# Turning the gathered expert rows on the tensor engine in float32r, with a float32r copy of the identity

A Trainium2 kernel in raw Bass, reviewed for correctness before it was run.

## The reference

~~~python
import math
import jax, jax.numpy as jnp
from jax import lax
import numpy as np
D_MODEL = 1024
BATCH = 1
SEQ = 256
DEPTH = 1
DEC_BATCH = 1
DEC_SEQ = 512
PAST_LEN = 128
GLA_HEADS = 4
GLA_DK = 64
GLA_DV = 128
GLA_GATE_RANK = 16
GLA_TAU = 16.0
GLA_CHUNK = 64
DIFF_HEADS = 4
DIFF_DH = 64
DIFF_DV = 2 * DIFF_DH
Q_BLOCK = 128
ROPE_THETA = 10000.0
N_EXPERTS = 16
EC_FACTOR = 2
D_EXPERT = 2 * D_MODEL
RMS_EPS = 1e-6
GLA_QK = GLA_HEADS * GLA_DK
GLA_V = GLA_HEADS * GLA_DV
DIFF_QK = DIFF_HEADS * 2 * DIFF_DH
DIFF_V = DIFF_HEADS * DIFF_DV
MIX_WIDTH = GLA_V + DIFF_V
IN_SIZES = (GLA_QK, GLA_QK, GLA_V, GLA_V, GLA_GATE_RANK, GLA_GATE_RANK, DIFF_QK, DIFF_QK, DIFF_V)
IN_WIDTH = sum(IN_SIZES)
kernel_name = "hymba_gla_diffattn_ec_moe_encoder"
def rms_norm(x, gain):
    xf = x.astype(jnp.float32)
    y = xf * lax.rsqrt(jnp.mean(xf * xf, axis=-1, keepdims=True) + RMS_EPS)
    return y * gain.astype(jnp.float32)
def lambda_init(layer):
    return 0.8 - 0.6 * math.exp(-0.3 * layer)
def apply_rope(x):
    T, dh = x.shape[1], x.shape[-1]
    inv_freq = jnp.power(ROPE_THETA, -jnp.arange(0, dh, 2, dtype=jnp.float32) / dh)
    ang = jnp.arange(T, dtype=jnp.float32)[:, None] * inv_freq[None, :]
    cos = jnp.cos(ang)[None, :, None, None, :]
    sin = jnp.sin(ang)[None, :, None, None, :]
    x1, x2 = x[..., : dh // 2], x[..., dh // 2:]
    return jnp.concatenate([x1 * cos - x2 * sin, x2 * cos + x1 * sin], axis=-1)
def gla_chunked(q, k, v, log_a, strict):
    B, T, H, DK = q.shape
    DV = v.shape[-1]
    C = GLA_CHUNK
    N = T // C
    def blk(t):
        return t.reshape(B, N, C, H, t.shape[-1]).transpose(0, 3, 1, 2, 4).astype(jnp.float32)
    q, k, v, log_a = blk(q), blk(k), blk(v), blk(log_a)
    b = jnp.cumsum(log_a, axis=3)
    b_mid = b[:, :, :, C // 2 - 1: C // 2, :]
    b_last = b[:, :, :, C - 1: C, :]
    scores = jnp.einsum('bhncd,bhnsd->bhncs', q * jnp.exp(b - b_mid), k * jnp.exp(b_mid - b))
    idx = jnp.arange(C)
    mask = (idx[:, None] > idx[None, :]) if strict else (idx[:, None] >= idx[None, :])
    scores = jnp.where(mask, scores, 0.0)
    o_intra = jnp.einsum('bhncs,bhnse->bhnce', scores, v)
    u = jnp.einsum('bhncd,bhnce->nbhde', k * jnp.exp(b_last - b), v)
    decay = jnp.exp(b_last[:, :, :, 0, :]).transpose(2, 0, 1, 3)
    def step(s, inp):
        d, du = inp
        return d[..., None] * s + du, s
    s0 = jnp.zeros((B, H, DK, DV), jnp.float32)
    _, s_prev = lax.scan(step, s0, (decay, u))
    o_inter = jnp.einsum('bhncd,nbhde->bhnce', q * jnp.exp(b), s_prev)
    o = o_intra + o_inter
    return o.transpose(0, 2, 3, 1, 4).reshape(B, T, H, DV)
def gla_mixer(q, k, v, og, lr_f, lr_b, wg_f, bg_f, wg_b, bg_b, norm_g):
    B, T, _ = q.shape
    q = q.reshape(B, T, GLA_HEADS, GLA_DK).astype(jnp.float32) * (GLA_DK ** -0.5)
    k = k.reshape(B, T, GLA_HEADS, GLA_DK)
    v = v.reshape(B, T, GLA_HEADS, GLA_DV)
    z_f = (lr_f @ wg_f).astype(jnp.float32) + bg_f.astype(jnp.float32)
    z_b = (lr_b @ wg_b).astype(jnp.float32) + bg_b.astype(jnp.float32)
    la_f = (jax.nn.log_sigmoid(z_f) / GLA_TAU).reshape(B, T, GLA_HEADS, GLA_DK)
    la_b = (jax.nn.log_sigmoid(z_b) / GLA_TAU).reshape(B, T, GLA_HEADS, GLA_DK)
    o_f = gla_chunked(q, k, v, la_f, False)
    fl = lambda t: jnp.flip(t, axis=1)
    o_b = fl(gla_chunked(fl(q), fl(k), fl(v), fl(la_b), True))
    o = rms_norm(o_f + o_b, norm_g).reshape(B, T, GLA_V)
    return o * jax.nn.silu(og.astype(jnp.float32))
def diff_attention(q, k, v, qn_g, kn_g, lq1, lk1, lq2, lk2, norm_g, lam_init):
    B, T, _ = q.shape
    q = q.reshape(B, T, DIFF_HEADS, 2, DIFF_DH)
    k = k.reshape(B, T, DIFF_HEADS, 2, DIFF_DH)
    v = v.reshape(B, T, DIFF_HEADS, DIFF_DV).astype(jnp.float32)
    q = apply_rope(rms_norm(q, qn_g)) * (DIFF_DH ** -0.5)
    k = apply_rope(rms_norm(k, kn_g))
    f32 = jnp.float32
    lam = (jnp.exp(jnp.sum(lq1.astype(f32) * lk1.astype(f32)))
           - jnp.exp(jnp.sum(lq2.astype(f32) * lk2.astype(f32))) + lam_init)
    nb = T // Q_BLOCK
    qb = q.reshape(B, nb, Q_BLOCK, DIFF_HEADS, 2, DIFF_DH).transpose(1, 0, 2, 3, 4, 5)
    def block(qblk):
        s = jnp.einsum('bqhmd,bkhmd->bhmqk', qblk, k)
        p = jax.nn.softmax(s, axis=-1)
        w = p[:, :, 0] - lam * p[:, :, 1]
        return jnp.einsum('bhqk,bkhe->bqhe', w, v)
    o = lax.map(block, qb)
    o = o.transpose(1, 0, 2, 3, 4).reshape(B, T, DIFF_HEADS, DIFF_DV)
    o = rms_norm(o, norm_g) * (1.0 - lam_init)
    return o.reshape(B, T, DIFF_V)
def expert_choice_ffn(h, w_router, w_gate, w_up, w_down):
    B, T, D = h.shape
    n = B * T
    cap = max(1, EC_FACTOR * n // N_EXPERTS)
    xt = h.reshape(n, D)
    aff = jax.nn.softmax((xt @ w_router).astype(jnp.float32), axis=-1)
    gates, idx = lax.top_k(aff.T, cap)
    xe = xt[idx]
    a = jnp.einsum('ecd,edf->ecf', xe, w_gate)
    u = jnp.einsum('ecd,edf->ecf', xe, w_up)
    ye = jnp.einsum('ecf,efd->ecd', jax.nn.silu(a) * u, w_down).astype(jnp.float32)
    ye = ye * gates[..., None]
    out = jnp.zeros((n, D), jnp.float32).at[idx.reshape(-1)].add(ye.reshape(-1, D))
    return out.reshape(B, T, D)
def encoder_layer(x, layer, norm1_g, w_in, gla_wg_f, gla_bg_f, gla_wg_b, gla_bg_b, gla_norm_g,
                  qk_norm_q, qk_norm_k, lambda_q1, lambda_k1, lambda_q2, lambda_k2, diff_norm_g,
                  w_out, norm2_g, w_router, w_gate, w_up, w_down):
    dt = x.dtype
    h = rms_norm(x, norm1_g).astype(dt)
    proj = h @ w_in
    offs = [int(o) for o in np.cumsum(IN_SIZES)[:-1]]
    gq, gk, gv, gog, glr_f, glr_b, dq, dk, dv = jnp.split(proj, offs, axis=-1)
    a = gla_mixer(gq, gk, gv, gog, glr_f, glr_b, gla_wg_f, gla_bg_f, gla_wg_b, gla_bg_b, gla_norm_g)
    d = diff_attention(dq, dk, dv, qk_norm_q, qk_norm_k, lambda_q1, lambda_k1, lambda_q2,
                       lambda_k2, diff_norm_g, lambda_init(layer))
    mix = jnp.concatenate([a, d], axis=-1).astype(dt)
    x = x + (mix @ w_out).astype(dt)
    h2 = rms_norm(x, norm2_g).astype(dt)
    x = x + expert_choice_ffn(h2, w_router, w_gate, w_up, w_down).astype(dt)
    return x
def setup_inputs(seed: int = 0) -> dict:
    key = jax.random.key(seed)
    ks = jax.random.split(key, 24)
    f32 = jnp.float32
    nrm = lambda k, shape, scale: jax.random.normal(k, shape, f32) * scale
    gain = lambda k, n: 1.0 + 0.01 * jax.random.normal(k, (DEPTH, n), f32)
    return {
        "x_prompt": jax.random.normal(ks[0], (BATCH, SEQ, D_MODEL), f32),
        "x_sample": jax.random.normal(ks[1], (DEC_BATCH, DEC_SEQ, D_MODEL), f32),
        "norm1_g": gain(ks[2], D_MODEL),
        "w_in": nrm(ks[3], (DEPTH, D_MODEL, IN_WIDTH), D_MODEL ** -0.5),
        "gla_wg_f": nrm(ks[4], (DEPTH, GLA_GATE_RANK, GLA_QK), GLA_GATE_RANK ** -0.5),
        "gla_bg_f": nrm(ks[5], (DEPTH, GLA_QK), 0.1),
        "gla_wg_b": nrm(ks[6], (DEPTH, GLA_GATE_RANK, GLA_QK), GLA_GATE_RANK ** -0.5),
        "gla_bg_b": nrm(ks[7], (DEPTH, GLA_QK), 0.1),
        "gla_norm_g": gain(ks[8], GLA_DV),
        "qk_norm_q": gain(ks[9], DIFF_DH),
        "qk_norm_k": gain(ks[10], DIFF_DH),
        "lambda_q1": nrm(ks[11], (DEPTH, DIFF_DH), 0.1),
        "lambda_k1": nrm(ks[12], (DEPTH, DIFF_DH), 0.1),
        "lambda_q2": nrm(ks[13], (DEPTH, DIFF_DH), 0.1),
        "lambda_k2": nrm(ks[14], (DEPTH, DIFF_DH), 0.1),
        "diff_norm_g": gain(ks[15], DIFF_DV),
        "w_out": nrm(ks[16], (DEPTH, MIX_WIDTH, D_MODEL), MIX_WIDTH ** -0.5),
        "norm2_g": gain(ks[17], D_MODEL),
        "w_router": nrm(ks[18], (DEPTH, D_MODEL, N_EXPERTS), D_MODEL ** -0.5),
        "w_gate": nrm(ks[19], (DEPTH, N_EXPERTS, D_MODEL, D_EXPERT), D_MODEL ** -0.5),
        "w_up": nrm(ks[20], (DEPTH, N_EXPERTS, D_MODEL, D_EXPERT), D_MODEL ** -0.5),
        "w_down": nrm(ks[21], (DEPTH, N_EXPERTS, D_EXPERT, D_MODEL), D_EXPERT ** -0.5),
    }
def reference(x_prompt, x_sample, norm1_g, w_in, gla_wg_f, gla_bg_f, gla_wg_b, gla_bg_b,
              gla_norm_g, qk_norm_q, qk_norm_k, lambda_q1, lambda_k1, lambda_q2, lambda_k2,
              diff_norm_g, w_out, norm2_g, w_router, w_gate, w_up, w_down):
    y_prompt = x_prompt
    y_sample = x_sample
    for l in range(DEPTH):
        lw = (norm1_g[l], w_in[l], gla_wg_f[l], gla_bg_f[l], gla_wg_b[l], gla_bg_b[l],
              gla_norm_g[l], qk_norm_q[l], qk_norm_k[l], lambda_q1[l], lambda_k1[l],
              lambda_q2[l], lambda_k2[l], diff_norm_g[l], w_out[l], norm2_g[l],
              w_router[l], w_gate[l], w_up[l], w_down[l])
        y_prompt = encoder_layer(y_prompt, l, *lw)
        y_sample = encoder_layer(y_sample, l, *lw)
    return (y_prompt, y_sample)
_drawn_inputs = setup_inputs
def setup_inputs(seed=0):
    import zlib
    import numpy as np
    out = dict(_drawn_inputs(seed))
    spreads = {}
    factors = {'norm1_g': 3.751,
     'gla_bg_f': 3.957,
     'gla_bg_b': 3.818,
     'gla_norm_g': 28.106,
     'qk_norm_q': 5.307,
     'qk_norm_k': 6.133,
     'lambda_k2': 2.758,
     'diff_norm_g': 97.638,
     'norm2_g': 17.052}
    for name, (base, spread) in spreads.items():
        noise = np.random.default_rng([zlib.crc32(name.encode()), seed]).standard_normal(out[name].shape)
        drawn = base * np.exp(spread * noise) if base else spread * noise
        out[name] = __import__('jax').numpy.asarray(drawn.astype(out[name].dtype))
    for name, factor in factors.items():
        out[name] = (out[name] * factor).astype(out[name].dtype)
    return out
~~~

## The kernel before

This version passed the check below.

Parts that the change does not touch are left out, as marked.

~~~python
from contextlib import ExitStack
import numpy as np
import concourse.bass as bass
from concourse import mybir
from concourse.alu_op_type import AluOpType as ALU
ACT = mybir.ActivationFunctionType
F32 = mybir.dt.float32
F32R = mybir.dt.float32r
U32 = mybir.dt.uint32
AX_X = mybir.AxisListType.X
P = 128
D = 1024
KD = D // P
T_PROMPT, T_SAMPLE = 256, 512
TOK = T_PROMPT + T_SAMPLE
NT = TOK // P
GROUPS = ((0, 2), (2, 4))
HEADS = 4
DK, DV = 64, 128
RANK = 16
CHUNK = 64
NCH = TOK // CHUNK
SL = 512
C_QK, C_V, C_OG, C_LR = 0, 512, 1024, 1536
C_DQ, C_DK, C_DV = 1568, 2080, 2592
SLICES = (C_QK, C_V, C_DQ, C_OG, C_DK, C_DV)
FIRST = 2
BODY = 4 * NT
FILL = {1: ("unit", 4, 0), 3: ("unit", 5, 0),
# ... lines 30 to 33 left out
FILL = {i: [x] for i, x in FILL.items()}
# ... lines 35 to 37 left out
STEP = {x: i for i, xs in FILL.items() for x in xs}
HALF_LOWS = {9: (0,), 10: (1,), 11: (2,), 12: (3,), 16: (4,), 17: (5,), 18: (6,), 20: (7,)}
EPS = 1e-6
TAU = 16.0
LAM_INIT = 0.2
NE = 16
FE = 2 * D
CAP_P, CAP_S = 2 * T_PROMPT // NE, 2 * T_SAMPLE // NE
CAP = CAP_P + CAP_S
FS = 512
NS = FE // FS
FC = FS // P
NQ = NE * NS
RAW = 8
CONV = 4
AHEAD = 3
TW = 2048
def rotary(i):
    if not 0 <= i < BODY or (i // NT) % 2:
        return None
    return i // NT // 2 * NT + i % NT
def tile_plan():
# ... lines 60 to 65 left out
    for i in range(BODY):
        h, t = i // NT, i % NT
        plan.append(("tok" if rotary(i) is None else "dqk", FIRST + h, t))
        if rotary(i - 2) is not None:
            plan.append(("rope", 0, rotary(i - 2)))
        if t == 1 and h + 1 < HEADS:
            plan += [("gate", h + 1, 0), ("gate", h + 1, 1)]
    return plan
# ... lines 74 to 93 left out
def build(nc, a, y_prompt, y_sample, h2_dram):
    ctx = ExitStack()
    with ctx:
        def sb(name, shape, dt=F32):
            return ctx.enter_context(nc.sbuf_tensor(name, shape, dt))
        def sem(name):
            return ctx.enter_context(nc.semaphore(name))
        ps = ctx.enter_context(nc.psum_tensor("ps", [P, 8, 512], F32))
# ... lines 102 to 121 left out
        Q = at("Q", 65536, [P, HEADS, TOK])
        K = at("K", 77824, [P, HEADS, TOK])
        V = at("V", 90112, [P, NT, SL])
        VD = at("VD", 77824, [P, NT, SL])
        QT = at("QT", 114688, [P, HEADS, TOK])
        KT = at("KT", 126976, [P, HEADS, TOK])
        OA = at("OA", 65536, [P, HEADS, NT, DV])
        OG = at("OG", 102400, [P, NT, SL])
        OD = at("OD", 90112, [P, NT, SL])
# ... lines 131 to 133 left out
        X = at("X", 139264, [P, NT, D])
# ... lines 135 to 156 left out
        gnorm2 = at("gnorm2", 212992, [P, D])
        gcol = at("gcol", 211328, [P, KD])
        wg = at("wg", 212992, [4 * RANK, HEADS, P])
        lrT = at("lrT", 215040, [4 * RANK, TOK])
        aff = at("aff", 215040, [96, 2 * P])
        pmask = at("pmask", 218112, [P, 2, P], U32)
        ogc = at("ogc", 219136, [P, 2])
        wr = at("wr", 212480, [P, KD, NE])
        ident = at("ident", 220160, [P, P])
        scanm = at("scanm", 220672, [P, TOK])
        st = at("st", 223744, [P, 192])
        bg = at("bg", 224512, [P, HEADS])
        nlam = at("nlam", 224544, [P, 4])
        bmid = at("bmid", 224576, [P, NCH])
        blast = at("blast", 224640, [P, NCH])
        decay = at("decay", 224704, [P, NCH])
        eps = at("eps", 224768, [P, 1])
        Ys = [at(f"Ys{j}", 163840 + 4096 * j, [P, D]) for j in range(2)]
        Yp = [at(f"Yp{j}", 172032 + 4096 * j, [P, D]) for j in range(2)]
        gTh = [at("gTh0", 180224, [P, FC, P], F32R), at("gTh1", 186368, [P, FC, P], F32R)]
        gTl = [at("gTl0", 182272, [P, FC, P], F32R), at("gTl1", 200704, [P, FC, P], F32R)]
        hid = at("hid", 184320, [P, FS])
        XTh = [at("XTh0", 131072, [P, KD, P], F32R), at("XTh1", 192512, [P, KD, P], F32R)]
        XTl = [at("XTl0", 135168, [P, KD, P], F32R), at("XTl1", 196608, [P, KD, P], F32R)]
        XE = at("XE", 188416, [P, D])
        tabf = at("tabf", 208896, [P, 4 * CAP])
        GR = 96
        topv = tabf[0:GR, 0:CAP_S]
        topi = tabf[0:GR, 64:64 + CAP_S].bitcast(U32)
        valr = tabf[0:GR, 128:128 + CAP]
        idxr = tabf[0:GR, 224:224 + CAP]
        gidx = tabf[:, 320:320 + NE].bitcast(U32)
        sidx = tabf[:, 336:336 + NE].bitcast(U32)
        pidx = tabf[:, 352:352 + NE].bitcast(U32)
        gate = tabf[:, 368:368 + NE]
        afft = at("afft", 210432, [P, 2, 3, 32])
        take = at("take", 211200, [P, NE])
        shift = at("shift", 211264, [P, NE])
        cand = at("cand", 211360, [P, 2 * GR])
        wout_low = slice_low
        gcol1 = st[:, 184:192]
        hsums = st[:, 64:112].rearrange("p (t m) -> p t m", t=NT)
        roots = st[:, 112:160].rearrange("p (t m) -> p t m", t=NT)
        gla_sums, gla_root = hsums[:, :, 0:4], roots[:, :, 0:4]
        s_x = [sem(f"x_loaded{t}") for t in range(NT)]
        s_first, s_const = sem("gain_and_identity_loaded"), sem("constants_loaded")
        s_wrg, s_cand, s_clear, s_wr, s_eps, s_zero = sem("router_scaled"), sem("candidates_ready"), sem("tables_cleared"), sem("router_loaded"), sem("epsilon_written"), sem("states_cleared")
        s_gt, s_gcol, s_lrg = sem("norm1_gains_turned"), sem("norm1_gains_copied"), sem("lowrank_weights_scaled")
        s_wlr, s_wg = sem("lowrank_weights_loaded"), sem("gate_weights_loaded")
# ... lines 206 to 231 left out
            ("silu_of_out_gate", "gla_head_sums", "gla_roots", "diff_roots", "diff_rows_mixed"))
        s_ogc = sem("head_gains_ready")
        s_mixa, s_mta_a, s_mha, s_mla, s_opa, s_xa = (sem(n) for n in
            ("gla_rows_mixed", "gla_mix_turned", "gla_mixT_high", "gla_mixT_low", "gla_half_projected", "gla_half_added"))
        s_mt, s_mta, s_mtd, s_op, s_x1 = (sem(n) for n in
            ("mix_turned", "mixT_from_act", "mixT_from_dve", "out_projected", "residual_added"))
        s_rt2, s_hn2, s_tr2, s_h2a, s_h2d = (sem(n) for n in
            ("root2", "normed2", "h2_turned", "h2T_from_act", "h2T_from_dve"))
        s_h2w = [sem(f"h2_stored{b}") for b in range(2)]
        s_lg, s_lmx, s_lex, s_aff, s_afT, s_afc = (sem(n) for n in
            ("router_logits", "router_max", "router_exp", "affinity", "affinity_turned", "affinity_copied"))
        s_vals = sem("top_values_listed")
        s_top, s_topT, s_route = sem("top_ready"), sem("top_turned"), sem("routes_ready")
        s_lamd, s_lame = sem("lambda_dots"), sem("lambda_exps")
        s_land = [sem(f"weight_tile_landed{i}") for i in range(RAW)]
        s_wh, s_wl, s_used = sem("tile_high_part"), sem("tile_low_part"), sem("tile_used")
        s_gat, s_xtp, s_xth, s_xtl = (sem(n) for n in
            ("rows_gathered", "rows_turned", "xT_high", "xT_low"))
        s_silu, s_hid, s_hT, s_gth, s_gtl = (sem(n) for n in
            ("silu_of_gate", "hidden_ready", "hidden_turned", "hiddenT_high", "hiddenT_low"))
        s_y, s_add, s_ylast = sem("y_gated"), sem("y_rows_added"), sem("last_rows_half_done")
        s_out = sem("residual_stored")
        s_pad = sem("spare_columns_cleared")
        s_issued = sem("first_gather_issued")
        s_tables = sem("gates_and_output_rows_ready")
        UNITS = tile_plan()
        NCONST = 17
        def unit_of(kind, s, t):
            return UNITS.index((kind, s, t))
        def slice_end(n):
            last = ("qk", 3, 1) if n == 0 else ("tok", n, NT - 1) if ("tok", n, 0) in UNITS else ("dqk", n, NT - 1)
            return UNITS.index(last) + 1
        def freed_count(u):
            who = evacuated_by(UNITS[u][0])
            if who == "both":
                return (s_zb, s_absz)[UNITS[u][2]], 2 * UNITS[u][1] + 2
            n = sum(evacuated_by(k[0]) == who for k in UNITS[:u + 1])
            return {"scaled": s_free_q, "act": s_free_a}[who], n
        LR_COPIED = freed_count(unit_of("lr", 0, 1))
        n_free_a = sum(evacuated_by(k[0]) == "act" for k in UNITS)
        n_free_q = sum(evacuated_by(k[0]) == "scaled" for k in UNITS)
        TILES = weight_plan()
        NTI = len(TILES)
        assert NTI % RAW == 0 and NTI % CONV == 0
        place = {t: n for n, t in enumerate(TILES)}
        def tile_used(kind, q):
            return s_used, place[kind, q, 1] + 1
        FILLED = [x for xs in FILL.values() for x in xs]
        HALVES = [x for x in FILLED if x[0] == "half"]
# ... lines 281 to 289 left out
        def act_buffer(q):
            return 1 if q == NQ - 1 else 0
        def rows_bank(e, half):
            return 6 if e == 0 and half == 1 else 7
        def root_place(v):
            return v % 2 * 3 + (2 if v < 2 else (v - 2) // 2)
# ... lines 296 to 300 left out
        ATT = [(g, h, t) for g in range(2) for t in range(GROUPS[g][1]) for h in range(HEADS)]
        block = ctx.enter_context(nc.Block())
        @block.sync
        def _(sp):
# ... lines 305 to 318 left out
            load_slice(1)
            with nc.allow_non_contiguous_dma(reason="256 gate biases, one a partition and head"):
                sp.dma_start(bg[0:DK, :], a["gla_bg_f"][0].rearrange("(h d) -> d h", d=DK)).then_inc(s_const, 16)
                sp.dma_start(bg[DK:P, :], a["gla_bg_b"][0].rearrange("(h d) -> d h", d=DK)).then_inc(s_const, 16)
# ... lines 323 to 370 left out
            for t in range(NT):
# ... lines 372 to 375 left out
                if t < NT - 2:
                    sp.wait_ge(s_hn2, t + 1)
                    sp.dma_start(h2_dram[t * P:(t + 1) * P, :], hn[:, t % 2, :]).then_inc(s_h2w[t % 2], 16)
                dst = y_prompt[0] if t < 2 else y_sample[0]
                r = t if t < 2 else t - 2
                sp.wait_ge(s_x1, 2 * (t + 1))
                sp.dma_start(dst[r * P:(r + 1) * P, :], X[:, t, :]).then_inc(s_out, 16)
            for n in range(RAW, NTI):
                sp.wait_ge(s_wl, n - RAW + 1)
                load_tile(n)
            sp.wait_ge(s_out, 16 * NT)
            sp.wait_ge(s_add, 32 * NE)
            for b in range(2):
                sp.wait_ge(s_h2w[b], 16 * (NT // 2))
        @block.gpsimd
        def _(pool):
# ... lines 392 to 401 left out
            def swap_halves(v):
# ... lines 403 to 406 left out
                B = tabs[:, 2 * s + 1, pos, :]
# ... lines 408 to 418 left out
                                   cum[:].rearrange("p (n c) -> p n c", n=NCH), ALU.subtract).then_inc(s_dlast, 1)
            def state_factors(h):
                pool.wait_ge(s_e4, h + 1)
                pool.tensor_tensor(khat[:], khat[:], K[:, h, :], ALU.mult).then_inc(s_kh, 1)
            def inter_queries(h):
                pool.wait_ge(s_e3, h + 1)
                pool.tensor_tensor(qhat[:], qhat[:], Q[:, h, :], ALU.mult).then_inc(s_qh, 1)
            last_minus(0)
            state_factors(0)
            inter_queries(0)
            pool.wait_ge(s_tab, 4)
            for i in range(BODY):
                h, t = i // NT + 1, i % NT
                if rotary(i) is not None:
                    swap_halves(rotary(i))
                if h < HEADS and t == 2:
                    last_minus(h)
                if h < HEADS and t == 3:
                    state_factors(h)
                if h < HEADS and t == 5:
                    inter_queries(h)
            def gather(e):
                if e >= 1:
                    pool.wait_ge(s_xtp, 2 * e)
                pool.indirect_dma_start(out=XE[0:CAP, :], out_offset=None, in_=h2_dram,
                                        in_offset=bass.IndirectOffsetOnAxis(ap=gidx[0:CAP, e:e + 1], axis=0))\
                    .then_inc(s_gat, 16)
            def add_rows(e):
                if e >= 1:
                    pool.wait_ge(s_add, 32 * e)
                pool.wait_ge(s_y, 2 * (e + 1))
                if e == NE - 1:
                    pool.wait_ge(s_ylast, 2)
                pool.indirect_dma_start(out=y_sample[0],
                                        out_offset=bass.IndirectOffsetOnAxis(ap=sidx[0:CAP_S, e:e + 1], axis=0),
                                        in_=Ys[e % 2][0:CAP_S, :], in_offset=None, compute_op=ALU.add)\
                    .then_inc(s_add, 16)
                pool.indirect_dma_start(out=y_prompt[0],
                                        out_offset=bass.IndirectOffsetOnAxis(ap=pidx[0:CAP_P, e:e + 1], axis=0),
                                        in_=Yp[e % 2][0:CAP_P, :], in_offset=None, compute_op=ALU.add)\
                    .then_inc(s_add, 16)
            pool.wait_ge(s_lg, NT)
            pool.memset(XTh[0][:, :, CAP:P].bitcast(F32), 0.0)
            pool.memset(XTl[0][:, :, CAP:P].bitcast(F32), 0.0)
            for j in range(2):
                pool.memset(gTh[j][:, :, CAP:P].bitcast(F32), 0.0)
                pool.memset(gTl[j][:, :, CAP:P].bitcast(F32), 0.0).then_inc(s_pad, 1)
            for b in range(2):
                pool.wait_ge(s_h2w[b], 16 * (NT // 2))
# ... lines 468 to 472 left out
            gather(1)
            pool.wait_ge(s_out, 16 * NT)
            pool.wait_ge(s_tables, 1)
            for e in range(NE):
# ... lines 477 to 480 left out
        def _(pe):
            def bank(b):
                return ps[:, b, :]
            def turn_norm(t):
# ... lines 485 to 487 left out
                for k in range(KD):
                    mm = pe.transpose(ps[:, 4 + 2 * (t % 2) + k // 4, (k % 4) * P:(k % 4 + 1) * P],
                                      hn[:, t % 2, k * P:(k + 1) * P], ident[:])
                    if k % 4 == 3:
                        mm.then_inc(s_tr1, 1)
# ... lines 493 to 499 left out
            def unit(kind, s, t):
# ... lines 501 to 504 left out
                if kind == "qk":
                    t0, n = GROUPS[t]
                    pe.wait_ge(s_ht_d, 2 * (t0 + n))
                    for k in range(KD):
                        if s == 0 and t == 0:
                            slice_ready(0, k)
                        mm = three(ps[:, b, 0:n * P].rearrange("p (t c) -> p t c", t=n),
# ... lines 512 to 527 left out
                elif kind == "gate":
                    t0, n = GROUPS[t]
                    if s == 0 and t == 0:
                        pe.wait_ge(s_wg, 64)
                        pe.wait_ge(*LR_COPIED)
                    mm = pe.matmul(ps[:, b, 0:n * P], wg[:, s, :], lrT[:, t0 * P:(t0 + n) * P],
                                   start=True, stop=True)
                elif kind == "rope":
                    pe.wait_ge(s_rope, t + 1)
                    for h in range(HEADS):
                        mm = pe.transpose(ps[:, b, h * P:(h + 1) * P], t1[t % 3][:, h * P:(h + 1) * P], ident[:])
                else:
                    for k in range(KD):
# ... lines 541 to 560 left out
            def turn_keys(h, g):
# ... lines 562 to 565 left out
                for t in range(n):
                    mm = pe.transpose(ps[:, 6 + g, t * P:(t + 1) * P],
                                      khat[:, (t0 + t) * P:(t0 + t + 1) * P], ident[:])
                mm.then_inc(s_kt, 1)
            def updates(h, g):
# ... lines 571 to 595 left out
            pe.wait_ge(s_first, 32)
            pe.transpose(ps[:, 2, 0:KD], grow[:], ident[0:KD, 0:KD]).then_inc(s_gt, 1)
            turn_norm(0)
            turn_norm(1)
# ... lines 600 to 611 left out
            for i in range(BODY):
# ... lines 613 to 616 left out
                if i < BODY - 2:
                    unit("tok" if rotary(i) is None else "dqk", FIRST + h, t)
                if rotary(i - 2) is not None:
                    unit("rope", 0, rotary(i - 2))
                if t == 0:
# ... lines 622 to 634 left out
            def fill(x):
# ... lines 636 to 642 left out
                elif kind == "turn":
                    pe.wait_ge(s_mixa, t + 1)
                    for k in range(4):
                        mm = pe.transpose(ps[:, bank_, k * P:(k + 1) * P], OA[:, k, t, :], ident[:])
                    mm.then_inc(s_mta_a, 1)
                elif kind == "dturn":
# ... lines 649 to 659 left out
            def diff_turned(t):
# ... lines 661 to 663 left out
                for k in range(4):
                    mm = pe.transpose(ps[:, turn_bank(t), k * P:(k + 1) * P], OD[:, t, k * P:(k + 1) * P], ident[:])
                mm.then_inc(s_mt, 1)
            def diff_half(v, f):
# ... lines 668 to 684 left out
            for i in range(len(ATT) + 4):
# ... lines 686 to 703 left out
                if 3 <= i < len(ATT) + 3:
# ... lines 705 to 711 left out
                    for k in range(n):
                        mm = pe.transpose(ps[:, 4, k * P:(k + 1) * P],
                                          wmix[v % 2][:, k * P:(k + 1) * P], ident[:])
                    mm.then_inc(s_wt, 1)
                if i >= len(ATT):
# ... lines 717 to 729 left out
            def rows_turned(v, f):
# ... lines 731 to 733 left out
                for k in range(4):
                    mm = pe.transpose(ps[:, 2 + f, k * P:(k + 1) * P],
                                      X[:, v, (4 * f + k) * P:(4 * f + k + 1) * P], ident[:])
                mm.then_inc(s_tr2, 1)
            def router_logits(v):
# ... lines 739 to 757 left out
                rows_turned(v - 1, 0)
                rows_turned(v - 1, 1)
                diff_half(v, 1)
                if v == NT - 1:
                    rows_turned(v, 0)
                router_logits(v - 1)
            rows_turned(NT - 1, 1)
            router_logits(NT - 1)
            pe.wait_ge(s_aff, 1)
            for j in range(2):
                mm = pe.transpose(ps[0:GR, 4, j * P:(j + 1) * P], afft[:, j].rearrange("p g e -> p (g e)"), ident[:])
            mm.then_inc(s_afT, 1)
            def keep_busy(n):
                for _ in range(n):
                    pe.matmul(ps[:, 1, :], wh[:, 0, 0:P], wh[:, 0, 0:512], start=True, stop=True)
            pe.wait_ge(s_wh, 1)
            keep_busy(38)
            pe.wait_ge(s_vals, 1)
            pe.transpose(ps[0:CAP, 0, 0:GR], valr, ident[0:GR, 0:GR])
            pe.wait_ge(s_cand, 1)
            pe.transpose(ps[0:CAP, 0, GR:2 * GR], idxr, ident[0:GR, 0:GR]).then_inc(s_topT, 1)
            keep_busy(26)
            pe.wait_ge(s_tables, 1)
            def turn_rows(e, half):
                if half == 0:
                    pe.wait_ge(s_gat, 16 * (e + 1))
                elif e >= 1:
                    pe.wait_ge(s_xtl, 2 * e + 1)
                for k in range(4 * half, 4 * half + 4):
                    mm = pe.transpose(ps[:, rows_bank(e, half), (k % 4) * CAP:(k % 4 + 1) * CAP],
                                      XE[0:CAP, k * P:(k + 1) * P], ident[0:CAP, 0:CAP])
                mm.then_inc(s_xtp, 1)
            def products(out, parts, rhs_h, rhs_l, first, last):
                hi, lo = parts
                pe.matmul(out, hi, rhs_h, start=first, stop=False)
                pe.matmul(out, lo, rhs_h, start=False, stop=False)
                return pe.matmul(out, hi, rhs_l, start=False, stop=last)
            def use_tile(n):
                kind, q, part_ = TILES[n]
                c = n % CONV
                pe.wait_ge(s_wl, n + 1)
                if kind in "gu":
                    h_, l_ = (w[:, c, :].rearrange("p (k f) -> p k f", k=4) for w in (wh, wl))
                    b = (0 if kind == "g" else 2) + q % 2
                    j = q // NS % 2
                    for k in range(4):
                        kk = 4 * part_ + k
                        mm = products(ps[:, b, :], (XTh[j][:, kk, :], XTl[j][:, kk, :]),
                                      h_[:, k, :], l_[:, k, :], kk == 0, kk == KD - 1)
                else:
                    h_, l_ = (w[:, c, :].rearrange("p (f d) -> p f d", f=2) for w in (wh, wl))
                    s = q % NS
                    final = n == NTI - 1
                    for f, half in ((0, 0), (1, 0), (0, 1), (1, 1)) if final else ((0, 0), (0, 1), (1, 0), (1, 1)):
                        ff = 2 * part_ + f
                        d = slice(half * 512, (half + 1) * 512)
                        mm = products(ps[:, 4 + half, :], (gTh[act_buffer(q)][:, ff, :], gTl[act_buffer(q)][:, ff, :]),
                                      h_[:, f, d], l_[:, f, d], s == 0 and ff == 0,
                                      s == NS - 1 and ff == FC - 1)
                        if final and (f, half) == (1, 0):
                            mm.then_inc(s_ylast, 1)
                mm.then_inc(s_used, 1)
            def turn_hidden(q):
# ... lines 821 to 823 left out
                for f in range(FC):
                    mm = pe.transpose(ps[:, 6, f * CAP:(f + 1) * CAP], hid[0:CAP, f * P:(f + 1) * P],
                                      ident[0:CAP, 0:CAP])
                mm.then_inc(s_hT, 1)
            def down(q):
                pe.wait_ge(s_gtl, q + 1)
                if q % NS == 0 and q >= NS:
                    pe.wait_ge(s_y, 2 * (q // NS))
                use_tile(place["d", q, 0])
# ... lines 833 to 838 left out
            for q in range(NQ):
                e = q // NS
                turns = q % NS == 1 and e + 1 < NE
                if q % NS == 0:
                    pe.wait_ge(s_xtl, 2 * e + (2 if e else 1))
# ... lines 844 to 861 left out
        def _(act):
            ch = Chain(act, s_act)
            act.preload_act_table_set("sqrt_and_others")
            act.dma_start(ident[:], a["ident"]).then_inc(s_first, 16)
            act.dma_start(grow[:], a["norm1_g"][0].rearrange("(k p) -> k p", p=P)).then_inc(s_first, 16)
            def root(out, sums, done):
# ... lines 868 to 878 left out
            def norm_turned(t):
                for f in range(2):
                    act.wait_ge(s_tr1, 2 * t + f + 1)
                    act.copy(HTh[:, 4 * f:4 * f + 4, t * P:(t + 1) * P],
                             ps[:, 4 + 2 * (t % 2) + f, :].rearrange("p (k c) -> p k c", k=4)).then_inc(s_ht_a, 1)
            def copy_unit(kind, s, t):
# ... lines 885 to 895 left out
                elif kind == "lr":
                    t0, n = (0, T_PROMPT) if t == 0 else (T_PROMPT, T_SAMPLE)
                    last = act.copy(lrT[:, t0:t0 + n], ps[0:4 * RANK, b, 0:n])
                elif kind == "rope":
                    dst, j = (QT if t < NT else KT), t % NT
                    last = act.copy(dst[:, :, j * P:(j + 1) * P],
                                    ps[:, b, :].rearrange("p (h c) -> p h c", h=HEADS))
                else:
                    last = act.copy({1: V, 3: OG, 5: VD}[s][:, t, :], ps[:, b, :])
                last.then_inc(s_free_a, 1)
            def squares(i):
# ... lines 907 to 954 left out
            def keys_copied(h, g):
                t0, n = GROUPS[g]
                act.wait_ge(s_kt, 2 * h + g + 1)
                act.copy(khT[:, t0:t0 + n, :], ps[:, 6 + g, 0:n * P].rearrange("p (t c) -> p t c", t=n))\
                    .then_inc(s_ktc, 1)
            def out_copied(h, g):
                t0, n = GROUPS[g]
                act.wait_ge(s_o, 2 * h + g + 1)
                act.copy(OA[:, h, t0:t0 + n, :], ps[:, 4 + g, 0:n * P].rearrange("p (t c) -> p t c", t=n))\
                    .then_inc(s_oc, 1)
            def wout_high_part(f, k):
# ... lines 966 to 970 left out
            act.wait_ge(s_gt, 1)
            act.copy(gcol1, ps[:, 2, 0:KD]).then_inc(s_gcol, 1)
            act.wait_ge(s_gcol, 1)
            norm_turned(0)
# ... lines 975 to 979 left out
            act.wait_ge(s_lrg, 1)
            act.copy(wlrh, wlr[:]).then_inc(s_lrh, 1)
            for c in range(4):
                norm_turned(c + 2)
# ... lines 984 to 1001 left out
            for i in range(BODY):
                h, t = i // NT, i % NT
                turning = t == NT - 1 and h + 1 < HEADS
                if turning:
                    high_parts(FIRST + h + 1, range(0, 4))
                if rotary(i) is not None:
                    squares(i)
                else:
# ... lines 1010 to 1014 left out
                if turning:
                    high_parts(FIRST + h + 1, range(4, KD))
                    inter_factors(h + 1)
                if rotary(i - 2) is not None:
                    copy_unit("rope", 0, rotary(i - 2))
                if rotary(i) is not None:
                    root_qk(rotary(i))
                if t == 4:
                    out_copied(h, 0)
                    out_copied(h, 1)
                if rotary(i) is not None:
                    rows_scaled(i)
                if t == 0:
                    keys_copied(h, 0)
                    keys_copied(h, 1)
                if t == 1 and h + 1 < HEADS:
                    softplus(h + 1)
                if t == 3 and h + 1 < HEADS:
                    factors(h + 1)
                if i == 3 * NT:
# ... lines 1035 to 1049 left out
            def diff_high(t):
                act.wait_ge(s_mt, t + 1)
                act.wait_ge(s_opa, HALVES.index(("half", t, 1)) + 1)
                act.copy(MTh[:, :, t * P:(t + 1) * P], ps[:, turn_bank(t), :].rearrange("p (k c) -> p k c", k=4))\
                    .then_inc(s_mta, 1)
            def gla_turned(t):
                x = ("turn", t, 0)
                act.wait_ge(s_mta_a, t + 1)
                act.copy(MTh[:, :, t * P:(t + 1) * P], ps[:, fill_bank(x), :].rearrange("p (k c) -> p k c", k=4))\
                    .then_inc(s_mha, 1)
            for i in range(len(ATT) + 4):
# ... lines 1061 to 1078 left out
                if 3 <= i < len(ATT) + 3:
# ... lines 1080 to 1082 left out
                    if v >= 2:
                        act.wait_ge(s_pv, v - 1)
                    act.copy(wT[v % 2][:, 0:n, :], ps[:, 4, 0:n * P]
                             .rearrange("p (t c) -> p t c", t=n)).then_inc(s_wtc, 1)
                if i == len(ATT) + 1:
                    diff_high(2)
                    diff_high(3)
                if i >= 4:
                    v = i - 4
                    g, h, t = ATT[v]
                    act.wait_ge(s_pv, v + 1)
                    act.copy(OD[:, GROUPS[g][0] + t, h * DV:(h + 1) * DV], ps[:, 5, 0:DV])
                    tt = GROUPS[g][0] + t
                    act.activation(squareD[:], ps[:, 5, 0:DV], ACT.Square,
# ... lines 1097 to 1106 left out
                for k in HALF_LOWS.get(i + 1, ()):
                    wout_high_part(1, k)
                if i >= 8 and i % 4 == 0:
                    diff_root((i - 8) // 4)
            diff_root(NT - 1)
# ... lines 1112 to 1115 left out
            def h2_copied(v):
                act.wait_ge(s_tr2, 2 * v + 1)
                if v >= 2:
                    act.wait_ge(s_lg, v - 1)
                act.copy(h2T[v % 2][:, 0:4, :], ps[:, 2, :].rearrange("p (k c) -> p k c", k=4)).then_inc(s_h2a, 1)
            for v in range(2, NT):
                if v + 2 < NT:
# ... lines 1123 to 1135 left out
            for t in range(NT - 2, NT):
                act.wait_ge(s_hn2, t + 1)
                act.dma_start(h2_dram[t * P:(t + 1) * P, :], hn[:, t % 2, :]).then_inc(s_h2w[t % 2], 16)
            def split(n):
                act.wait_ge(s_land[n % RAW], 16 * (n // RAW + 1))
                if n >= CONV:
                    act.wait_ge(s_used, n - CONV + 1)
                act.copy(wh[:, n % CONV, :], raw[:, n % RAW, :]).then_inc(s_wh, 1)
            def xt_copy(e, half):
                act.wait_ge(s_xtp, 2 * e + (half + 1))
                act.copy(XTh[e % 2][:, 4 * half:4 * half + 4, 0:CAP],
                         ps[:, rows_bank(e, half), 0:4 * CAP].rearrange("p (k c) -> p k c", k=4)).then_inc(s_xth, 1)
            def gated(e):
                act.wait_ge(*tile_used("d", NS * e + NS - 1))
                if e >= 2:
                    act.wait_ge(s_add, 32 * (e - 1))
                for half in range(2):
                    c = slice(half * 512, (half + 1) * 512)
                    act.mul(Ys[e % 2][0:CAP_S, c], ps[0:CAP_S, 4 + half, :], gate[0:CAP_S, e:e + 1])
                    act.mul(Yp[e % 2][0:CAP_P, c], ps[CAP_S:CAP, 4 + half, :], gate[CAP_S:CAP, e:e + 1])\
                        .then_inc(s_y, 1)
            def turned(q):
                act.wait_ge(s_hT, q + 1)
                act.copy(gTh[act_buffer(q)][:, :, 0:CAP], ps[:, 6, 0:FC * CAP].rearrange("p (f c) -> p f c", f=FC)).then_inc(s_gth, 1)
            act.wait_ge(s_op, 2 * NT)
            for n in range(AHEAD):
                split(n)
            act.wait_ge(s_clear, 2)
            act.wait_ge(s_top, CAP_S // 8)
            act.copy(valr[0:NE, 0:CAP_S], topv[0:NE, :])
            act.copy(valr[32:32 + NE, 0:CAP_S], topv[32:32 + NE, ::-1])
            act.copy(valr[64:64 + NE, CAP_S:CAP], topv[64:64 + NE, 0:CAP_P]).then_inc(s_vals, 1)
            act.wait_ge(s_tables, 1)
            xt_copy(0, 0)
            xt_copy(0, 1)
            for n in range(NTI):
                kind, q, part_ = TILES[n]
                if part_ == 0 and kind == "u" and q >= 1:
                    turned(q - 1)
                if part_ == 0 and q // NS + 1 < NE and (kind, q % NS) in (("u", 1), ("d", 0)):
                    xt_copy(q // NS + 1, 0 if kind == "u" else 1)
                if n >= 1 and TILES[n - 1][0] == "u" and TILES[n - 1][2] == 1:
                    act.wait_ge(*tile_used("u", TILES[n - 1][1]))
                    act.activation(hid[0:CAP], ps[0:CAP, TILES[n - 1][1] % 2, :], ACT.Silu).then_inc(s_silu, 1)
                if n >= 1 and TILES[n - 1][0] == "d" and TILES[n - 1][1] % NS == NS - 1 and TILES[n - 1][2] == 1:
                    gated(TILES[n - 1][1] // NS)
                if n == place["d", NQ - 2, 1]:
                    turned(NQ - 1)
                if n + AHEAD < NTI:
                    split(n + AHEAD)
            e = NE - 1
            act.wait_ge(s_ylast, 1)
            act.wait_ge(s_add, 32 * (e - 1))
            act.mul(Ys[e % 2][0:CAP_S, 0:512], ps[0:CAP_S, 4, :], gate[0:CAP_S, e:e + 1])
            act.mul(Yp[e % 2][0:CAP_P, 0:512], ps[CAP_S:CAP, 4, :], gate[CAP_S:CAP, e:e + 1]).then_inc(s_y, 1)
            act.wait_ge(*tile_used("d", NQ - 1))
            act.mul(Yp[e % 2][0:CAP_P, 512:D], ps[CAP_S:CAP, 5, :], gate[CAP_S:CAP, e:e + 1]).then_inc(s_y, 1)
        @block.vector
        def _(dve):
# ... lines 1195 to 1200 left out
            def normed(t):
                dve.wait_ge(s_rt1, t + 1)
                ch.link(dve.reciprocal(st[:, 16 + t:17 + t], st[:, 16 + t:17 + t]))
                if t >= 2:
                    dve.wait_ge(s_tr1, 2 * (t - 1))
                dve.tensor_scalar(hn[:, t % 2, :], X[:, t, :], st[:, 16 + t:17 + t], None, ALU.mult)\
                    .then_inc(s_hn1, 1)
            def norm_low(t):
# ... lines 1209 to 1250 left out
            def mask(h, g):
                t0, n = GROUPS[g]
                dve.wait_ge(s_sc, 2 * h + g + 1)
                if h >= 1 and g == 0:
                    dve.wait_ge(s_o, 2 * h)
                for d in range(2):
# ... lines 1257 to 1344 left out
            dve.tensor_tensor_reduce(lamv[:, 2, :], lamv[:, 2, :], lamv[:, 3, :], 1.0, 0.0,
                                     ALU.mult, ALU.add, nlam[:, 1:2]).then_inc(s_lamd, 1)
            dve.tensor_scalar(ogc[:, 1:2], ogc[:, 1:2], 1.0 - LAM_INIT, None, ALU.mult).then_inc(s_ogc, 1)
            dve.wait_ge(s_lame, 1)
            ch.link(dve.tensor_tensor(nlam[:, 0:1], nlam[:, 3:4], nlam[:, 2:3], ALU.subtract))
            ch.mark(dve.tensor_scalar(nlam[:, 0:1], nlam[:, 0:1], -LAM_INIT, None, ALU.add))
            below_zero(0)
            sums(0)
# ... lines 1353 to 1356 left out
            for i in range(BODY):
# ... lines 1358 to 1361 left out
                v = rotary(i)
                turning = t == NT - 1 and h + 1 < HEADS
                if turning:
                    low_parts(FIRST + h + 1, range(0, 4))
                if v is not None:
                    sum_squares(v)
                if turning:
# ... lines 1369 to 1604 left out
_INPUTS = ("x_prompt", "x_sample", "norm1_g", "w_in", "gla_wg_f", "gla_bg_f", "gla_wg_b", "gla_bg_b",
           "gla_norm_g", "qk_norm_q", "qk_norm_k", "lambda_q1", "lambda_k1", "lambda_q2", "lambda_k2",
           "diff_norm_g", "w_out", "norm2_g", "w_router", "w_gate", "w_up", "w_down")
def shape_constants():
# ... lines 1609 to 1612 left out
    A = np.concatenate([cos, cos], 1).reshape(4, P, DK).transpose(1, 0, 2)
    B = np.concatenate([-sin, sin], 1).reshape(4, P, DK).transpose(1, 0, 2)
# ... lines 1615 to 1624 left out
def kernel(**inputs):
# ... lines 1626 to 1631 left out
    for name, x in data.items():
        arrays[f"in_{name}"] = x
        aps[name] = nc.dram_tensor(f"in_{name}", x.shape, mybir.dt.from_np(x.dtype), kind="ExternalInput").ap()
    y_prompt = nc.dram_tensor("y_prompt", (1, T_PROMPT, D), F32, kind="ExternalOutput").ap()
    y_sample = nc.dram_tensor("y_sample", (1, T_SAMPLE, D), F32, kind="ExternalOutput").ap()
    h2 = nc.dram_tensor("h2_rows", (TOK, D), F32, kind="Internal").ap()
# ... lines 1638 to 1641 left out
~~~

## The change

The gathered token rows of each expert are turned by eight PE transposes. This version issues them with float32r operands instead of float32, so that they take the faster PE path. `XE` becomes a float32r tile that the gather fills through a float32 view, so the bytes arrive unrounded. ScalarE writes a float32r identity, `ident_r`, once into the space of the finished residual tile `X`, and the transposes write a float32r view of the same PSUM bank. The later high/low split into `XTh` and `XTl` reads PSUM as before.

~~~diff
--- before.py
+++ after.py
@@ -177,9 +177,10 @@
         gTl = [at("gTl0", 182272, [P, FC, P], F32R), at("gTl1", 200704, [P, FC, P], F32R)]
         hid = at("hid", 184320, [P, FS])
         XTh = [at("XTh0", 131072, [P, KD, P], F32R), at("XTh1", 192512, [P, KD, P], F32R)]
         XTl = [at("XTl0", 135168, [P, KD, P], F32R), at("XTl1", 196608, [P, KD, P], F32R)]
-        XE = at("XE", 188416, [P, D])
+        XE = at("XE", 188416, [P, D], F32R)
+        ident_r = at("ident_r", 139264, [P, P], F32R)
         tabf = at("tabf", 208896, [P, 4 * CAP])
         GR = 96
         topv = tabf[0:GR, 0:CAP_S]
         topi = tabf[0:GR, 64:64 + CAP_S].bitcast(U32)
@@ -252,8 +253,9 @@
         s_y, s_add, s_ylast = sem("y_gated"), sem("y_rows_added"), sem("last_rows_half_done")
         s_out = sem("residual_stored")
         s_pad = sem("spare_columns_cleared")
         s_issued = sem("first_gather_issued")
+        s_identr = sem("identity_copied")
         s_tables = sem("gates_and_output_rows_ready")
         UNITS = tile_plan()
         NCONST = 17
         def unit_of(kind, s, t):
@@ -439,9 +441,9 @@
                     inter_queries(h)
             def gather(e):
                 if e >= 1:
                     pool.wait_ge(s_xtp, 2 * e)
-                pool.indirect_dma_start(out=XE[0:CAP, :], out_offset=None, in_=h2_dram,
+                pool.indirect_dma_start(out=XE[0:CAP, :].bitcast(F32), out_offset=None, in_=h2_dram,
                                         in_offset=bass.IndirectOffsetOnAxis(ap=gidx[0:CAP, e:e + 1], axis=0))\
                     .then_inc(s_gat, 16)
             def add_rows(e):
                 if e >= 1:
@@ -778,15 +780,17 @@
             pe.transpose(ps[0:CAP, 0, GR:2 * GR], idxr, ident[0:GR, 0:GR]).then_inc(s_topT, 1)
             keep_busy(26)
             pe.wait_ge(s_tables, 1)
             def turn_rows(e, half):
+                if e == 0 and half == 0:
+                    pe.wait_ge(s_identr, 1)
                 if half == 0:
                     pe.wait_ge(s_gat, 16 * (e + 1))
                 elif e >= 1:
                     pe.wait_ge(s_xtl, 2 * e + 1)
                 for k in range(4 * half, 4 * half + 4):
-                    mm = pe.transpose(ps[:, rows_bank(e, half), (k % 4) * CAP:(k % 4 + 1) * CAP],
-                                      XE[0:CAP, k * P:(k + 1) * P], ident[0:CAP, 0:CAP])
+                    mm = pe.transpose(ps[:, rows_bank(e, half), (k % 4) * CAP:(k % 4 + 1) * CAP].bitcast(F32R),
+                                      XE[0:CAP, k * P:(k + 1) * P], ident_r[0:CAP, 0:CAP])
                 mm.then_inc(s_xtp, 1)
             def products(out, parts, rhs_h, rhs_l, first, last):
                 hi, lo = parts
                 pe.matmul(out, hi, rhs_h, start=first, stop=False)
@@ -1164,8 +1168,10 @@
             act.wait_ge(s_top, CAP_S // 8)
             act.copy(valr[0:NE, 0:CAP_S], topv[0:NE, :])
             act.copy(valr[32:32 + NE, 0:CAP_S], topv[32:32 + NE, ::-1])
             act.copy(valr[64:64 + NE, CAP_S:CAP], topv[64:64 + NE, 0:CAP_P]).then_inc(s_vals, 1)
+            act.wait_ge(s_out, 16 * NT)
+            act.copy(ident_r[:], ident[:]).then_inc(s_identr, 1)
             act.wait_ge(s_tables, 1)
             xt_copy(0, 0)
             xt_copy(0, 1)
             for n in range(NTI):
~~~

## The check

The check is the build for the chip, then a run in the instruction-level simulator with its race detector on. The run must end, and the outputs must be finite and agree with the reference within bounds. The ways it can end:

A. it passes
B. a data race: two accesses to the same memory (SBUF, PSUM or DRAM) that nothing orders, a PSUM bank conflict among them
C. a semaphore race: a wait that different increments can meet, or an increment or clear that is not ordered with a wait and can change what the wait sees
D. deadlock or hang: instructions wait on each other for ever, whether the build finds the cycle, the simulator stops, or the run times out
E. NaN or inf turns up in an output or on the way
F. wrong values: finite, but they differ from the reference by more than the check allows
G. a read of memory that was never written or still holds another tile's data, or an access out of bounds
H. the build refuses the kernel: no space, an operand or instruction that the hardware rules do not allow, or a check of the builder such as low-precision accumulation
I. the chip stops the program with an error

## The review, before the run

**Placement of `ident_r`.** It takes 512 bytes per partition, 139264 to 139776, which is `X[:, 0, 0:128]`. `XTl0` ends at 135168 + 4096 = 139264. `X` ends at 139264 + 6·4096 = 163840, where `Ys0` begins. Among the visible expert-phase tiles, none lies in this range. `raw`, `wh` and `wl` need 65536 + 32768 + 32768 = 131072 bytes, which fits exactly below `XTh0`; their declarations are not shown.

**Earlier readers of `X[:, 0]`.**
- The store DMAs each add 16 to `s_out`. Six give 96, and ScalarE waits for `16 * NT` = 96, the full total, so shared increments cannot satisfy it early.
- The PE reads in `rows_turned` come before `s_tr2`, which ScalarE waits on in `h2_copied`. ScalarE has also passed `s_top`, which lies behind the affinities and all logits.
- The VectorE reads for the normed rows come before `s_hn2`, on which ScalarE waits before its own two stores of h2.

No unordered write is visible.

**`ident_r` to PE.** The copy increments `s_identr` once. PE waits for 1 before the first transpose of expert 0, and its program order covers the rest. Nothing rewrites the tile. The copy also reads `ident`, but nobody writes that any more.

**Deadlock.** The new ScalarE wait comes after the increment of `s_vals`, so PE can still produce `s_topT` and VectorE can still reach `s_tables`. The `s_out` stores need only `s_x1` and earlier work, all finished by `s_top`. Sync reaches all six before its later `load_tile` loop. There is no cycle.

**`XE` reuse.** Gather e still waits for `s_xtp` at 2e, and PE waits for `s_gat` at 16(e+1). Both halves still increment `s_xtp`. Rows 96 to 127 are never read, since both operands use `0:CAP`.

**PSUM.** Four blocks of 96 words fill 384 of 512 words, inside one bank. The bank choice and the `s_xtl` guard for the second half are unchanged. `xt_copy` reads the same 4-byte words as F32.

**Operand types.** Input, identity and output are all float32r. The PSUM page of the Trainium skill says that a transpose writes its input dtype uncast, so the matching `.bitcast(F32R)` on the output is what is wanted. N = 96 is even and M = 128.

**DMA.** The DMA page of the Trainium skill says that a float32r destination always casts. The gather's `.bitcast(F32)` keeps it a plain float32 copy on GpSimd.

**Least trusted place: unrounded float32 bits read as float32r.** Elsewhere the kernel writes float32r operands through a copy that rounds, then keeps the remainder as a second part. `XE` holds full float32 bits.
- A transpose that moves bits leaves PSUM exact, and `XTl` still holds the remainder.
- A simulator that rounds the operand first makes `XTl` almost zero, and expert inputs lose their low part. Routing is already fixed by then, so this would be a uniform small error in y, though the three-product scheme hints at tight bounds.
- A builder that demands a rounding producer for every float32r operand would refuse the gather. The careful copy into `ident_r`, where a bitcast of `ident` would have had exact values, hints that such a rule may exist.

Against refusal, the passing version already writes float32r operands through a float32 view: `pool.memset(XTh[0][:, :, CAP:P].bitcast(F32), 0.0)`. Those columns are read by the expert products. It is weaker evidence than it looks, because zeros need no rounding. Against rounding, the skill describes the transpose output as uncast.

**Other.** One more semaphore is unlikely to exhaust the 256 on the core, of which some are reserved. Every byte that the transposes read has been written, so NaN has no source.

Chances: A 0.56, B 0.04, C 0.01, D 0.02, E 0.01, F 0.15, G 0.02, H 0.18, I 0.01.

Forecast: A

## The result

The version passed the check. It also gave the right result on a Trainium2 chip.

## An earlier try

An earlier version of this change read memory that it had not written, or went out of bounds:

~~~text
RuntimeError: Attempt to read data for sbuf tensor ident_r_138 (id: 96) accessed memory that's potentially conflicting with
  - ident_114 (line 106, 
~~~

From that version to this one:

~~~diff
--- before.py
+++ after.py
@@ -172,21 +172,20 @@
         decay = at("decay", 224704, [P, NCH])
         eps = at("eps", 224768, [P, 1])
         Ys = [at(f"Ys{j}", 163840 + 4096 * j, [P, D]) for j in range(2)]
         Yp = [at(f"Yp{j}", 172032 + 4096 * j, [P, D]) for j in range(2)]
         gTh = [at("gTh0", 180224, [P, FC, P], F32R), at("gTh1", 186368, [P, FC, P], F32R)]
         gTl = [at("gTl0", 182272, [P, FC, P], F32R), at("gTl1", 200704, [P, FC, P], F32R)]
         hid = at("hid", 184320, [P, FS])
         XTh = [at("XTh0", 131072, [P, KD, P], F32R), at("XTh1", 192512, [P, KD, P], F32R)]
         XTl = [at("XTl0", 135168, [P, KD, P], F32R), at("XTl1", 196608, [P, KD, P], F32R)]
-        XE = at("XE", 188416, [P, D])
-        XE_r = at("XE_r", 188416, [P, D], F32R)
-        ident_r = at("ident_r", 220160, [P, P], F32R)
+        XE = at("XE", 188416, [P, D], F32R)
+        ident_r = at("ident_r", 139264, [P, P], F32R)
         tabf = at("tabf", 208896, [P, 4 * CAP])
         GR = 96
         topv = tabf[0:GR, 0:CAP_S]
         topi = tabf[0:GR, 64:64 + CAP_S].bitcast(U32)
         valr = tabf[0:GR, 128:128 + CAP]
         idxr = tabf[0:GR, 224:224 + CAP]
         gidx = tabf[:, 320:320 + NE].bitcast(U32)
         sidx = tabf[:, 336:336 + NE].bitcast(U32)
         pidx = tabf[:, 352:352 + NE].bitcast(U32)
@@ -249,18 +248,19 @@
         s_wh, s_wl, s_used = sem("tile_high_part"), sem("tile_low_part"), sem("tile_used")
         s_gat, s_xtp, s_xth, s_xtl = (sem(n) for n in
             ("rows_gathered", "rows_turned", "xT_high", "xT_low"))
         s_silu, s_hid, s_hT, s_gth, s_gtl = (sem(n) for n in
             ("silu_of_gate", "hidden_ready", "hidden_turned", "hiddenT_high", "hiddenT_low"))
         s_y, s_add, s_ylast = sem("y_gated"), sem("y_rows_added"), sem("last_rows_half_done")
         s_out = sem("residual_stored")
         s_pad = sem("spare_columns_cleared")
         s_issued = sem("first_gather_issued")
+        s_identr = sem("identity_copied")
         s_tables = sem("gates_and_output_rows_ready")
         UNITS = tile_plan()
         NCONST = 17
         def unit_of(kind, s, t):
             return UNITS.index((kind, s, t))
         def slice_end(n):
             last = ("qk", 3, 1) if n == 0 else ("tok", n, NT - 1) if ("tok", n, 0) in UNITS else ("dqk", n, NT - 1)
             return UNITS.index(last) + 1
         def freed_count(u):
@@ -436,19 +436,19 @@
                 if h < HEADS and t == 2:
                     last_minus(h)
                 if h < HEADS and t == 3:
                     state_factors(h)
                 if h < HEADS and t == 5:
                     inter_queries(h)
             def gather(e):
                 if e >= 1:
                     pool.wait_ge(s_xtp, 2 * e)
-                pool.indirect_dma_start(out=XE[0:CAP, :], out_offset=None, in_=h2_dram,
+                pool.indirect_dma_start(out=XE[0:CAP, :].bitcast(F32), out_offset=None, in_=h2_dram,
                                         in_offset=bass.IndirectOffsetOnAxis(ap=gidx[0:CAP, e:e + 1], axis=0))\
                     .then_inc(s_gat, 16)
             def add_rows(e):
                 if e >= 1:
                     pool.wait_ge(s_add, 32 * e)
                 pool.wait_ge(s_y, 2 * (e + 1))
                 if e == NE - 1:
                     pool.wait_ge(s_ylast, 2)
                 pool.indirect_dma_start(out=y_sample[0],
@@ -775,25 +775,27 @@
             pe.wait_ge(s_wh, 1)
             keep_busy(38)
             pe.wait_ge(s_vals, 1)
             pe.transpose(ps[0:CAP, 0, 0:GR], valr, ident[0:GR, 0:GR])
             pe.wait_ge(s_cand, 1)
             pe.transpose(ps[0:CAP, 0, GR:2 * GR], idxr, ident[0:GR, 0:GR]).then_inc(s_topT, 1)
             keep_busy(26)
             pe.wait_ge(s_tables, 1)
             def turn_rows(e, half):
+                if e == 0 and half == 0:
+                    pe.wait_ge(s_identr, 1)
                 if half == 0:
                     pe.wait_ge(s_gat, 16 * (e + 1))
                 elif e >= 1:
                     pe.wait_ge(s_xtl, 2 * e + 1)
                 for k in range(4 * half, 4 * half + 4):
                     mm = pe.transpose(ps[:, rows_bank(e, half), (k % 4) * CAP:(k % 4 + 1) * CAP].bitcast(F32R),
-                                      XE_r[0:CAP, k * P:(k + 1) * P], ident_r[0:CAP, 0:CAP])
+                                      XE[0:CAP, k * P:(k + 1) * P], ident_r[0:CAP, 0:CAP])
                 mm.then_inc(s_xtp, 1)
             def products(out, parts, rhs_h, rhs_l, first, last):
                 hi, lo = parts
                 pe.matmul(out, hi, rhs_h, start=first, stop=False)
                 pe.matmul(out, lo, rhs_h, start=False, stop=False)
                 return pe.matmul(out, hi, rhs_l, start=False, stop=last)
             def use_tile(n):
                 kind, q, part_ = TILES[n]
                 c = n % CONV
@@ -1161,18 +1163,20 @@
                 act.copy(gTh[act_buffer(q)][:, :, 0:CAP], ps[:, 6, 0:FC * CAP].rearrange("p (f c) -> p f c", f=FC)).then_inc(s_gth, 1)
             act.wait_ge(s_op, 2 * NT)
             for n in range(AHEAD):
                 split(n)
             act.wait_ge(s_clear, 2)
             act.wait_ge(s_top, CAP_S // 8)
             act.copy(valr[0:NE, 0:CAP_S], topv[0:NE, :])
             act.copy(valr[32:32 + NE, 0:CAP_S], topv[32:32 + NE, ::-1])
             act.copy(valr[64:64 + NE, CAP_S:CAP], topv[64:64 + NE, 0:CAP_P]).then_inc(s_vals, 1)
+            act.wait_ge(s_out, 16 * NT)
+            act.copy(ident_r[:], ident[:]).then_inc(s_identr, 1)
             act.wait_ge(s_tables, 1)
             xt_copy(0, 0)
             xt_copy(0, 1)
             for n in range(NTI):
                 kind, q, part_ = TILES[n]
                 if part_ == 0 and kind == "u" and q >= 1:
                     turned(q - 1)
                 if part_ == 0 and q // NS + 1 < NE and (kind, q % NS) in (("u", 1), ("d", 0)):
                     xt_copy(q // NS + 1, 0 if kind == "u" else 1)
~~~

## Which parts matter

Each of these was run through the same check:

- the change without its part at lines 443 to 443 (from `pool.indirect_dma_start(out=XE[0:CAP, :], out_offset=None, in_=h2_dram`) of the kernel before: passed the check
- the change without its part at lines 1168 to 1168 (from `act.wait_ge(s_tables, 1)`) of the kernel before: deadlocked ("DeadlockException: Deadlock detected! / simulate(): machine quiescent with 20 timeline(s) still parked — deadlock: /   core 0 I-10482: parked on SemWait { wait: SyncWait { sync_type: semaphore, id: 230, ant_name: Some("rows_turned"), wait_mode: sem_ge_imm, wait_value: Some(1), wait_reg: None }, receive_overhead_ns: 8 }")

## Why

The change holds because each new read has a real writer and a semaphore between the two, and because the new tile sits in space that is no longer in use.

**The identity.** `act.copy(ident_r[:], ident[:]).then_inc(s_identr, 1)` writes the tile, and PE executes `pe.wait_ge(s_identr, 1)` before the first transpose of expert 0. PE program order covers all later experts.

The earlier try shows the small slip that breaks this. It declared `ident_r` at 220160, the address of `ident`, as a second tensor with another dtype, and wrote nothing through that name. The simulator refused the read: `Attempt to read data for sbuf tensor ident_r_138` accessed memory "potentially conflicting with" `ident_114`. The bytes were right, but they belonged to another tensor. The passing version gives `ident_r` its own 512 bytes per partition at 139264 and fills them.

**The rows.** The earlier try also had `XE_r` over `XE` at 188416. The message, as far as it is printed, concerns `ident_r`; whether `XE_r` would have been refused as well was not run. The passing version has one tensor, `XE`, declared `F32R`, and the gather writes a `.bitcast(F32)` view of it. Writer and reader therefore name the same tensor.

**The space.** Address 139264 is `X[:, 0, 0:128]`. `XTl0` ends there: 135168 + 4096 = 139264. The store DMAs of `X` each add 16 to `s_out`. There are NT = 6, and `act.wait_ge(s_out, 16 * NT)` asks for 96, the whole total, so it cannot be met early. PE's reads of `X` in `rows_turned` precede the logits and hence the top-k that ScalarE has already awaited through `s_top`. Dropping only the `s_out` wait while keeping the copy was not run. In the printed code it is the line that orders the overwrite after the stores.

**No cycle.** A run without the two ScalarE lines deadlocked, parked on `rows_turned` with wait value 1.
- PE's calls of `turn_rows` are in left-out lines. At `turn_rows(0, 0)` it stops at `pe.wait_ge(s_identr, 1)` and issues no row transpose, so `s_xtp` stays 0.
- ScalarE goes on past `s_tables` to `xt_copy(0, 0)`, which waits for `s_xtp` at 2·0 + 1 = 1. The value matches the message, though the message does not name the engine.
- The missing increment of `s_identr` is the cause.

In the full version the copy needs `s_out`, `s_top` and earlier work, none of which depends on the row transposes. Placing the copy after `xt_copy(0, 0)` in ScalarE's program would have made a true cycle (not run).

**Numbers.** Input, identity and output of the transpose are all float32r, and `xt_copy` reads the bank as F32 words as before. The builder accepted this and the outputs agreed within bounds, in the simulator and on the chip.

The gather's `.bitcast(F32)` is not what makes the check pass: the run without it, with a float32r destination and a float32 source, passed too. Either no rounding happened there, or rounding costs less than the bounds allow. The evidence does not say which. It also does not show whether the transpose itself keeps every bit of an unrounded operand. No timing is shown, so a gain in speed is open.

## On a chip

A simulator pass leaves open how the real PE treats full float32 bits that are labelled float32r; here the result on a Trainium2 chip was right, which settles it for these inputs to within the bounds but not bit for bit. That rests on the reported run. Nothing shown compares the PSUM bits after the transpose.

## The review in hindsight

The forecast was right. The step that decided it was the check of the writer and the place of `ident_r`: the free range at 139264, the full count of 96 on `s_out`, and "The copy increments `s_identr` once. PE waits for 1 before the first transpose of expert 0". The run without the two ScalarE lines confirms that PE really depends on that increment, and the review's argument that the new wait closes no cycle held.

The review put its doubt on unrounded bits and a possible refusal, with 0.18 on H. The builder refused neither the gather with its float32 view nor the one with a float32r destination.

The review says of the gather that "`.bitcast(F32)` keeps it a plain float32 copy", which stands. The run without that view passed as well, so the check does not rest on it.

The review read the real copy into `ident_r` as a hint of a rounding rule. The earlier try offers another reason for it: a second tensor laid over `ident` and never written under its own name was refused. Whether a bitcast view of `ident` itself would have passed was not run.

## What to carry to other kernels

When a tile is to be read as another dtype, read or write it through a view of the same tensor, or copy it into a tile of its own, and check separately whether the builder accepts that dtype's writers and what the reading engine does with the bits under that dtype. A second tensor declared over the same address and never written can be refused even though the bytes are right. When the copy takes over the space of a finished buffer, find the waits that cover that buffer's last readers on every engine, its store DMAs included, and check that each asks for a count that includes the last reader, which for store DMAs that share one semaphore, as on `s_out` here, is the full count. Then check that the copy stands before anything in its own engine's program that needs its consumer's result.
